# A change to a kernel

A Trainium2 kernel in raw Bass. Each change is traced through the code before it is run; then its result is given, and at the end why.

## The inputs

From the reference program:

~~~python
D_MODEL = 1024
BATCH = 1
SEQ = 1024
DEPTH = 1
HEAD_DIM = 64
N_Q_HEADS = 8
N_KV_HEADS = 2
ATTN_WIDTH = N_Q_HEADS * HEAD_DIM
KV_WIDTH = N_KV_HEADS * HEAD_DIM
CONV_WIDTH = D_MODEL - ATTN_WIDTH
MIX_WIDTH = ATTN_WIDTH + CONV_WIDTH
CONV_KERNEL = 31
WINDOW = 128
BLOCK = 128
ROPE_THETA = 10000.0
EPS = 1e-6
IN_WIDTH = ATTN_WIDTH + 2 * KV_WIDTH + ATTN_WIDTH + 2 * CONV_WIDTH + CONV_WIDTH
kernel_name = "hybrid_swa_sink_conformer_adaln"
_drawn_inputs = setup_inputs
def setup_inputs(seed: int = 0) -> dict:
    key = jax.random.key(seed)
    ks = jax.random.split(key, 16)
    f32 = jnp.float32
    n = lambda k, shape, s: jax.random.normal(k, shape, f32) * s
    return {
        "x": n(ks[0], (BATCH, SEQ, D_MODEL), 1.0),
        "c": n(ks[1], (BATCH, D_MODEL), 1.0),
        "w_ada": n(ks[2], (DEPTH, D_MODEL, 3 * D_MODEL), 0.5 * D_MODEL ** -0.5),
        "b_ada": n(ks[3], (DEPTH, 3 * D_MODEL), 0.02),
        "norm_w": 1.0 + n(ks[4], (DEPTH, D_MODEL), 0.02),
        "w_in": n(ks[5], (DEPTH, D_MODEL, IN_WIDTH), D_MODEL ** -0.5),
        "q_norm_w": 1.0 + n(ks[6], (DEPTH, HEAD_DIM), 0.02),
        "k_norm_w": 1.0 + n(ks[7], (DEPTH, HEAD_DIM), 0.02),
        "sinks": n(ks[8], (DEPTH, N_Q_HEADS), 0.5),
        "conv_w": n(ks[9], (DEPTH, CONV_KERNEL, CONV_WIDTH), CONV_KERNEL ** -0.5),
        "conv_b": n(ks[10], (DEPTH, CONV_WIDTH), 0.02),
        "ln_w": 1.0 + n(ks[11], (DEPTH, CONV_WIDTH), 0.02),
        "ln_b": n(ks[12], (DEPTH, CONV_WIDTH), 0.02),
        "w_out": n(ks[13], (DEPTH, MIX_WIDTH, D_MODEL), MIX_WIDTH ** -0.5),
    }
def setup_inputs(seed=0):
    import zlib
    import numpy as np
    out = dict(_drawn_inputs(seed))
    spreads = {}
    factors = {'b_ada': 7.04,
     'norm_w': 8.0,
     'q_norm_w': 8.0,
     'k_norm_w': 8.0,
     'sinks': 64.0,
     'conv_b': 26.486,
     'ln_w': 39.335,
     'ln_b': 40.595}
    for name, (base, spread) in spreads.items():
        noise = np.random.default_rng([zlib.crc32(name.encode()), seed]).standard_normal(out[name].shape)
        drawn = base * np.exp(spread * noise) if base else spread * noise
        out[name] = __import__('jax').numpy.asarray(drawn.astype(out[name].dtype))
    for name, factor in factors.items():
        out[name] = (out[name] * factor).astype(out[name].dtype)
    return out
~~~

## The kernel

This version passes the check below. Parts that the changes do not touch are left out, as marked.

~~~python
from contextlib import ExitStack
import numpy as np
import concourse.bass as bass
from concourse import mybir
F32 = mybir.dt.float32
F32R = mybir.dt.float32r
U8 = mybir.dt.uint8
ALU = mybir.AluOpType
ACT = mybir.ActivationFunctionType
AX = mybir.AxisListType
P = 128
D = 1024
S = 1024
HALF = 512
KT = D // P
NT = S // P
DH = 64
# ... lines 18 to 20 left out
TAPS = 31
PAD = TAPS - 1
ZW = S + 32
NCT = 4
EPS = 1e-6
FILL = -1.0e38
U = 256
Q0, K0, GA0, A0, G0, GB0 = 0, 512, 768, 1280, 1792, 2304
def build(nc, x, c, w_ada, b_ada, norm_w, w_in, q_norm_w, k_norm_w, sinks,
          conv_w, conv_b, ln_w, ln_b, w_out, rope_rows, out):
    base = 16512
    def at(name, shape, dtype, offset):
        return nc.alloc_sbuf_tensor_at(name, [P] + shape, dtype, offset=base + offset)
    H_AT, W_AT, RAW_AT, XG_AT, C_AT, S_AT = 0, 65536, 131072, 143360, 176128, 201216
    Z_AT = W_AT
    h = at("h", [2, KT, S], F32R, H_AT)
    wts = at("wts", [4, 2, KT, U], F32R, W_AT)
    sel0 = at("sel0", [NH, P], F32, Z_AT)
    pcur = [at("pcur0", [GRP, P], F32, Z_AT + 4096), at("pcur1", [GRP, P], F32, XG_AT + 24576)]
    pprev = [at("pprev0", [GRP, P], F32, Z_AT + 6144), at("pprev1", [GRP, P], F32, XG_AT + 26624)]
# ... lines 41 to 46 stand in the diff
    junk = at("junk", [D], F32, Z_AT + 6656)
    ada_acc = at("ada_acc", [2, 2, 2 * P], F32, Z_AT + 10752)
    gdiag = at("gdiag", [NT, P], F32, Z_AT + 8192)
    raw = at("raw", [3, 1024], F32, RAW_AT)
    xs = at("xs", [NT, D], F32, XG_AT)
    att = at("att", [NCT, S], F32, XG_AT)
    gb = at("gb", [NCT, S], F32, XG_AT + 16384)
    gacc = at("gacc", [D], F32, XG_AT + 16384)
    sel1 = at("sel1", [NH, P], F32, XG_AT + 16384 + 12288)
    xr = at("xr", [NT, D], F32, XG_AT)
    z = at("z", [NCT, ZW], F32, C_AT)
    cacc = at("cacc", [2, S], F32, C_AT + 4 * 4 * ZW)
    slab = at("slab", [3, KT, 2, P], F32, C_AT)
    lnbuf = at("lnbuf", [2, ZW], F32, C_AT + 2 * 4 * ZW)
    v = at("v", [5, P], F32, S_AT)
    qT = at("qT", [GRP, P], F32, S_AT + 2560)
    kT = at("kT", [2, P], F32, S_AT + 4608)
    ropr = at("ropr", [P], F32, S_AT + 5632)
    tab = at("tab", [2, 2, NKV, DH], F32, S_AT + 6144)
    gbc = at("gbc", [D], F32, S_AT)
    obuf = at("obuf", [2, HALF], F32, S_AT + 4096)
# ... lines 68 to 73 left out
    ident = small("ident", [P])
    ones = small("ones", [P])
# ... lines 76 to 81 left out
    mhalf = small("mhalf", [10])
    cact = small("cact", [KT])
    tiny = small("tiny", [12])
    ssx = small("ssx", [NT])
    rsx = small("rsx", [NT])
# ... lines 87 to 97 left out
    lnc = small("lnc", [4, NCT])
    assert spot[0] <= 229344 - base, spot[0]
    C_C, C_NW, C_SH, C_SC, C_GT, C_CB, C_LW, C_LB = 0, 8, 16, 24, 32, 40, 44, 48
    with ExitStack() as ctx:
        def psum(name, shape):
            return ctx.enter_context(nc.psum_tensor(name, [P] + shape, F32))
        def sem(name):
            return ctx.enter_context(nc.semaphore(name))
        pm = psum("pm", [3, HALF])
        ps = psum("ps", [2, HALF])
        tr = psum("tr", [2, HALF])
        pv = psum("pv", [HALF])
        s_vec, s_cw, s_bc = sem("s_vec"), sem("s_cw"), sem("s_bc")
        s_x = [sem(f"s_x{t}") for t in range(NT)]
        s_slab = [sem(f"s_slab{i}") for i in range(3)]
        s_raw = [sem(f"s_raw{i}") for i in range(3)]
        s_rope = sem("s_rope")
        s_xr = [sem(f"s_xr{t}") for t in range(NT)]
        s_out = sem("s_out")
        g_const, g_rsx, g_lo, g_tab = sem("g_const"), sem("g_rsx"), sem("g_lo"), sem("g_tab")
        g_rs, g_mask, g_rope = sem("g_rs"), sem("g_mask"), sem("g_rope")
        g_blk0, g_ylo, g_fin, g_link = sem("g_blk0"), sem("g_ylo"), sem("g_fin"), sem("g_link")
# ... lines 120 to 126 stand in the diff
        a_link = sem("a_link")
        d_cact, d_xn, d_ada, d_ab, d_hhi, d_hlo = sem("d_cact"), sem("d_xn"), sem("d_ada"), sem("d_ab"), sem("d_hhi"), sem("d_hlo")
        d_glu, d_conv, d_gp, d_gcol, d_ss, d_qn = sem("d_glu"), sem("d_conv"), sem("d_gp"), sem("d_gcol"), sem("d_ss"), sem("d_qn")
        d_cp, d_nmx, d_rden, d_gate, d_ya = sem("d_cp"), sem("d_nmx"), sem("d_rden"), sem("d_gate"), sem("d_ya")
        d_gdiag, d_s23, d_dm, d_var, d_ldiag, d_e, d_v, d_yb, d_o, d_link = (
            sem("d_gdiag"), sem("d_s23"), sem("d_dm"), sem("d_var"), sem("d_ldiag"), sem("d_e"), sem("d_v"),
            sem("d_yb"), sem("d_o"), sem("d_link"))
# ... lines 134 to 143 stand in the diff
        def transfers(u, p):
            src, c0 = units[u]
            if src is w_in:
                return 4 if GA0 <= c0 < A0 else 1
            return 2 if p == 0 else 1
        raw_due = []
        total = [0, 0, 0]
        for r, (kind, i) in enumerate(raws):
            total[r % 3] += 16 * (transfers(*pieces[i]) if kind == "w" else 1)
            raw_due.append(total[r % 3])
        def split_done(u, p=1):
            return pieces.index((u, p)) + 1
# ... lines 156 to 161 stand in the diff
            k0 = 0
            for vec, n in ((c, 8), (norm_w, 8), (b_ada, 24), (conv_b, 4), (ln_w, 4), (ln_b, 4)):
                sp.dma_start(vrows[k0:k0 + n, :], vec[0].rearrange("(r p) -> r p", p=P)).then_inc(s_vec, 16)
                k0 += n
            for t in range(4):
                sp.dma_start(xs[:, t, :], x[0, t * P:(t + 1) * P, :]).then_inc(s_x[t], 16)
            def load_raw(r):
                kind, i = raws[r]
                if r >= 3:
                    was, n = raws[r - 3]
                    sp.wait_ge(g_lo if was == "w" else d_gp, n + 1)
                dst = raw[:, r % 3, :]
                if kind == "g":
                    sp.dma_start(dst, w_ada[0, i * P:(i + 1) * P, 2 * D:3 * D]).then_inc(s_raw[r % 3], 16)
                    return
                u, p = pieces[i]
                src, c0 = units[u]
                if src is w_out and p == 0:
                    for g in range(NKV):
                        sp.dma_start(raw[g * DH:(g + 1) * DH, r % 3, :].rearrange("p (k n) -> p k n", k=4),
                                     src[0, g * 256:(g + 1) * 256, c0:c0 + U].rearrange("(k p) n -> p k n", p=DH)
# ... lines 183 to 195 left out
            def load_slab(k):
                if k >= 3:
                    sp.wait_ge(p_ada, k - 2)
# ... lines 199 to 205 left out
            sp.dma_start(cwrows[0:TAPS, :], conv_w[0]).then_inc(s_cw, 16)
# ... lines 207 to 210 left out
            sp.dma_start(wqk[:, 0, :], q_norm_w.to_broadcast([P, DH])).then_inc(s_bc, 16)
            sp.dma_start(wqk[:, 1, :], k_norm_w.to_broadcast([P, DH])).then_inc(s_bc, 16)
            sp.dma_start(snk[:, :], sinks.to_broadcast([P, NH])).then_inc(s_bc, 16)
            for k in range(3, KT):
                load_slab(k)
            for t in range(4, NT):
                sp.dma_start(xs[:, t, :], x[0, t * P:(t + 1) * P, :]).then_inc(s_x[t], 16)
            def load_rope(t):
                if t:
                    sp.wait_ge(g_tab, t)
                sp.dma_start(ropr[:, :], rope_rows[t * P:(t + 1) * P, :]).then_inc(s_rope, 16)
            r = 4
            while raws[r] != ("w", 12):
                load_raw(r)
                r += 1
            load_rope(0)
            load_raw(r)
            load_raw(r + 1)
            r += 2
            for t in range(1, NT):
                load_rope(t)
# ... lines 232 to 244 stand in the diff
                sp.dma_start(out[0, t * P:(t + 1) * P, n * HALF:(n + 1) * HALF],
                             xr[:, t, n * HALF:(n + 1) * HALF]).then_inc(s_out, 16)
            sp.wait_ge(s_out, 16 * 2 * NT)
        @block.gpsimd
        def _(gp):
            linked = [0]
            def link(ins):
                linked[0] += 1
                ins.then_inc(g_link, 1)
                gp.wait_ge(g_link, linked[0])
            gp.memset(ones[:, :], 1.0).then_inc(g_const, 1)
            gp.memset(mhalf[:, :], -0.5).then_inc(g_const, 1)
            gp.wait_ge(g_const, 2)
            gp.affine_select(out=ident[:, :], in_=ones[:, :], compare_op=ALU.is_equal, fill=0.0,
                             base=0, pattern=[[-1, P]], channel_multiplier=1).then_inc(g_const, 1)
            link(gp.affine_select(out=junk[:, 0:P], in_=ones[:, :], compare_op=ALU.is_gt, fill=0.0,
                                  base=0, pattern=[[1, P]], channel_multiplier=-1))
            gp.tensor_copy(later[:, :], junk[:, 0:P]).then_inc(g_const, 1)
            def rms_x(half):
                gp.wait_ge(a_ssx, 4 * half + 4)
                sl = slice(4 * half, 4 * half + 4)
                link(gp.tensor_scalar(tiny[:, 0:4], ssx[:, sl], 1.0 / D, EPS, ALU.mult, ALU.add))
                gp.tensor_tensor(rsx[:, sl], tiny[:, 0:4], mhalf[:, 0:4], ALU.pow).then_inc(g_rsx, 1)
            def w_lo(i):
                gp.wait_ge(a_hi, i + 1)
                slot, ks = whalf(i)
                gp.tensor_tensor(wts[:, slot, 1, ks, :],
                                 raw[:, raw_at["w", i] % 3, :].rearrange("p (k n) -> p k n", k=4),
                                 wts[:, slot, 0, ks, :].bitcast(F32), ALU.subtract).then_inc(g_lo, 1)
# ... lines 274 to 292 left out
            def rms_qk(t):
# ... lines 294 to 297 left out
                gp.tensor_tensor(rsq[:, :], tiny[:, 0:10], mhalf[:, :], ALU.pow).then_inc(g_rs, 1)
            def rope(t):
# ... lines 300 to 304 left out
                for i, part, grp, n in ((0, q, NKV, GRP), (1, k, 1, NKV)):
                    src = qk[:, part].rearrange("p (g j d) -> p g j d", g=grp, d=DH)
# ... lines 307 to 314 left out
                gp.tensor_tensor(rot1[:, :], rot1[:, :], rot2[:, :], ALU.add).then_inc(g_rope, 1)
# ... lines 316 to 327 left out
            for n in range(12):
# ... lines 329 to 335 left out
                if b2 == 0:
                    gp.wait_ge(a_sel, 2)
                    gp.affine_select(out=sel0[:, :, :], in_=sel0[:, :, :], compare_op=ALU.is_ge, fill=FILL,
                                     base=0, pattern=[[0, NH], [-1, P]], channel_multiplier=1).then_inc(g_blk0, 1)
                if n + 1 < NT:
                    tables(n + 1)
# ... lines 342 to 363 stand in the diff
                gp.wait_ge(s_xr[t], 16)
                sl = slice(n * HALF, (n + 1) * HALF)
                gp.tensor_tensor(xr[:, t, sl], xr[:, t, sl], obuf[:, i % 2, :], ALU.add).then_inc(g_fin, 1)
        @block.tensor
        def _(pe):
            pe.wait_ge(g_const, 4)
            pe.wait_ge(s_vec, 96)
            pe.transpose(pv[:, 0:52], vrows[0:52, :], ident[0:52, 0:52]).then_inc(p_rows, 1)
            def x_transposes(idx):
# ... lines 373 to 377 left out
                for t in range(4):
                    last = pe.transpose(tr[:, k % 2, t * P:(t + 1) * P], xs[:, 4 * half + t, k * P:(k + 1) * P], ident[:, :])
                last.then_inc(p_xT, 1)
            def ada_bank(k):
                return pv if k % 2 == 0 else ps[:, 1, :]
# ... lines 383 to 402 left out
            def channel_step(out, slot, col, half, k):
                sl = slice(half * HALF, (half + 1) * HALF)
# ... lines 405 to 415 left out
            for k in range(KT):
# ... lines 417 to 422 left out
                for bank, slot, col in early:
                    last = channel_step(bank, slot, col, 0, k)
                    if k == KT - 1:
                        last.then_inc(p_main, 1)
# ... lines 427 to 435 left out
            channel_tile(ps[:, 1, :], 1, 0, 1).then_inc(p_main, 1)
            channel_tile(pv[:, :], 0, 0, 1).then_inc(p_main, 1)
            pe.wait_ge(a_tanh, 1)
            channel_tile(pm[:, 0, :], 1, P, 1).then_inc(p_main, 1)
            pe.wait_ge(a_tanh, 2)
            channel_tile(pm[:, 1, :], 0, P, 1).then_inc(p_main, 1)
            def bank(i):
                return pm[:, (i - 6) % 3, :]
            def wait_bank(i):
# ... lines 445 to 451 left out
                elif j < 16:
                    pair, part = (j - 8) // 4, (j - 8) % 4
                    if part < 2:
                        pe.wait_ge(a_tanh, 4 + 2 * pair + part + 1)
                    else:
                        pe.wait_ge(d_glu, 4 + 2 * pair + part - 1)
# ... lines 458 to 462 left out
            for pair in range(2):
                for slot in (2, 0):
                    if pair == 0:
                        pe.wait_ge(g_lo, split_done(2 if slot == 2 else 3))
                    for half in range(2):
# ... lines 468 to 470 left out
                        last.then_inc(p_main, 1)
# ... lines 472 to 477 left out
            def transpose_qk(b):
# ... lines 479 to 487 left out
                pe.transpose(tr[:, 1, 0:P], rot1[:, 512:640], ident[:, :]).then_inc(p_T, 1)
            def scores(b, jj):
# ... lines 490 to 495 left out
                if 2 * (b - 1) + jj > 0:
                    pe.wait_ge(d_cp, 2 * (b - 1) + jj)
# ... lines 498 to 516 left out
            def times_v(b, g):
                pe.wait_ge(g_mask, 2 * b + g + 1)
                pe.wait_ge(a_v, b + 1)
                if b:
                    pe.wait_ge(a_att, b)
# ... lines 522 to 527 left out
                last.then_inc(p_PV, 1)
# ... lines 529 to 545 left out
            for t in range(NT):
                ts = slice(t * P, (t + 1) * P)
                for part in range(2):
                    i = 16 + 2 * t + part
                    for k in range(KT):
                        if t == 0 and part == 1 and k % 4 == 0:
                            pe.wait_ge(g_lo, split_done(6, k // 4))
                        attention_step(t, part * KT + k)
                        if k == 0:
                            wait_bank(i)
                        if part == 0:
                            o = bank(i).rearrange("p (s n) -> p s n", s=2)
                            w_hi, w_lo = wts[:, 2:4, 0, k, :], wts[:, 2:4, 1, k, :]
                        else:
                            o = bank(i)[:, 0:256]
                            w_hi, w_lo = wts[:, 1, 0, k, :], wts[:, 1, 1, k, :]
                        x_hi, x_lo = h[:, 0, k, ts], h[:, 1, k, ts]
                        pe.matmul(o, x_hi, w_hi, start=(k == 0), stop=False)
                        pe.matmul(o, x_hi, w_lo, start=False, stop=False)
                        last = pe.matmul(o, x_lo, w_hi, start=False, stop=(k == KT - 1))
                    last.then_inc(p_main, 1)
            def gate_row():
                pe.wait_ge(d_gdiag, 1)
                pe.wait_ge(a_pt, 2 * NT)
# ... lines 570 to 626 stand in the diff
                                         start=True, stop=True)
                    last.then_inc(p_bc, 1)
            for i in range(2 * NT):
                if i >= 5:
                    pe.wait_ge(d_o, i - 4)
# ... lines 632 to 639 stand in the diff
        def _(act):
            linked = [0]
            def link(ins):
                linked[0] += 1
                ins.then_inc(a_link, 1)
                act.wait_ge(a_link, linked[0])
            act.wait_ge(p_rows, 1)
            act.activation(cols[:, :], pv[:, 0:52], ACT.Copy).then_inc(a_cols, 1)
            act.wait_ge(a_cols, 1)
            act.activation(cact[:, :], cols[:, C_C:C_C + KT], ACT.Tanh, scale=0.5).then_inc(a_cols, 1)
            def sum_x(t):
# ... lines 651 to 653 left out
                act.activation(junk[:, :], xs[:, t, :], ACT.Square, accum_out=ssx[:, t:t + 1]).then_inc(a_ssx, 1)
            def w_hi(i):
# ... lines 656 to 658 left out
                if free[u]:
                    act.wait_ge(p_main, free[u])
                slot, ks = whalf(i)
                act.activation(wts[:, slot, 0, ks, :], raw[:, r % 3, :].rearrange("p (k n) -> p k n", k=4),
                               ACT.Copy).then_inc(a_hi, 1)
            def modulate(idx):
# ... lines 665 to 670 left out
                act.activation(h32[:, idx % 2, :], tr[:, idx % 2, :], ACT.Identity, scale=modA[:, k:k + 1],
                               bias=modB[:, k:k + 1]).then_inc(a_h32, 1)
# ... lines 673 to 678 left out
            act.activation(cw[:, :, :], pv[:, 64:192].rearrange("p (i t) -> p i t", t=32)[:, :, 0:TAPS], ACT.Copy,
                           scale=0.5).then_inc(a_cols, 1)
# ... lines 681 to 688 left out
            def tanh_g(i, half, src, use):
                act.wait_ge(p_main, use + 1)
                act.activation(z[:, i, PAD + half * HALF:PAD + (half + 1) * HALF], src, ACT.Tanh,
                               scale=0.5).then_inc(a_tanh, 1)
# ... lines 693 to 709 left out
            def squares_v(t):
                act.wait_ge(p_main, 16 + 2 * t + 2)
# ... lines 712 to 714 left out
                if t >= 5:
                    act.wait_ge(p_PV, 2 * (t - 4) + 2)
# ... lines 717 to 720 left out
                act.activation(v[:, t % 5, :], bank(17 + 2 * t)[:, P:2 * P], ACT.Copy, scale=0.5).then_inc(a_v, 1)
            def copy_pt(b, g):
                act.wait_ge(p_PT, 2 * b + g + 1)
                if b:
                    act.wait_ge(p_PV, 2 * b + g - 1)
                act.activation(pcur[g][:, :, :], tr[:, g, :].rearrange("p (j n) -> p j n", j=GRP), ACT.Copy).then_inc(a_pt, 1)
# ... lines 727 to 737 left out
            def copy_qk(b):
# ... lines 739 to 742 left out
                act.activation(kT[:, b % 2, :], tr[:, 1, 0:P], ACT.Copy).then_inc(a_qT, 1)
            def copy_scores(b, jj):
# ... lines 745 to 748 left out
                src = ps[:, :, :].rearrange("p g (j s n) -> p (g j) s n", j=2, s=2)[:, :, b % 2, :]
                act.activation(s[:, 4 * jj:4 * jj + 4, :], src, ACT.Copy).then_inc(a_sel, 1)
# ... lines 751 to 756 left out
            def copy_att(b):
                act.wait_ge(p_PV, 2 * b + 2)
                act.activation(att[:, :, b * P:(b + 1) * P], pv[:, :].rearrange("p (j n) -> p j n", j=GRP),
                               ACT.Copy).then_inc(a_att, 1)
            def tanh_gate(m, half):
                i = 32 + 2 * m + half
                act.wait_ge(p_main, i + 1)
                if m < NCT:
                    if m == 0:
                        act.wait_ge(d_gcol, 1)
                    if m == 2:
                        act.wait_ge(p_PV, 16)
# ... lines 769 to 771 left out
                else:
                    if m > NCT:
                        act.wait_ge(d_ya, 2 * (m - NCT - 1) + half + 1)
                    dst = obuf[:, half, :]
                act.activation(dst, bank(i), ACT.Tanh, scale=0.5).then_inc(a_tanh, 1)
            for n in range(16):
# ... lines 778 to 793 left out
                if 0 <= b4 < NT:
                    copy_att(b4)
                if n == 11:
                    tanh_gate(2, 0)
                    tanh_gate(2, 1)
                if 0 <= b3 < NT:
                    normalize(b3)
                if 0 <= b2 < NT:
                    copy_scores(b2, 1)
                if n >= 8 and n != 10:
                    tanh_gate(n - 8, 0)
                if 7 <= n < 11:
                    w_hi(2 * n)
                    w_hi(2 * n + 1)
                if n == 12:
                    w_hi(22)
                    w_hi(23)
                if n == 13:
                    act.wait_ge(p_gbc, 1)
                    act.wait_ge(p_PV, 16)
# ... lines 814 to 844 stand in the diff
            def link(ins):
                linked[0] += 1
                ins.then_inc(d_link, 1)
                dve.wait_ge(d_link, linked[0])
            dve.wait_ge(a_cols, 2)
            link(dve.scalar_tensor_tensor(out=cact[:, :], in0=cact[:, :], scalar=1.0, in1=cols[:, C_C:C_C + KT],
                                          op0=ALU.add, op1=ALU.mult))
            dve.tensor_scalar(cact[:, :], cact[:, :], 0.5, None, ALU.mult).then_inc(d_cact, 1)
            dve.tensor_scalar(bs1[:, :], cols[:, C_SC:C_SC + KT], 1.0, None, ALU.add)
            for i, (c0, f) in enumerate(((C_LW, 0.5), (C_LB, 0.5), (C_LW, 0.25), (C_LB, 0.25))):
                last = dve.tensor_scalar(lnc[:, i, :], cols[:, c0:c0 + NCT], f, None, ALU.mult)
            last.then_inc(d_cact, 1)
            def normalize_x(t):
                dve.tensor_scalar(xs[:, t, :], xs[:, t, :], rsx[:, t:t + 1], None, ALU.mult).then_inc(d_xn, 1)
            def ada_sums(k):
# ... lines 860 to 864 left out
                for i in range(3):
                    for ch in range(2):
                        ct = 3 * ch + i
                        acc = ada_acc[:, k % 2, ch, :]
                        src = slab[:, k % 3, ct, :, :].rearrange("p a n -> p (a n)")
                        if i == 0:
                            ins = dve.tensor_scalar(acc, src, cact[:, ct:ct + 1], None, ALU.mult)
                        else:
                            dve.wait_ge(d_ada, 6 * k + 2 * i + ch - 1)
                            ins = dve.scalar_tensor_tensor(out=acc, in0=src, scalar=cact[:, ct:ct + 1], in1=acc,
                                                           op0=ALU.mult, op1=ALU.add)
                        ins.then_inc(d_ada, 1)
            def ada_finish(k):
                dve.wait_ge(p_ada, k + 1)
                b = pv if k % 2 == 0 else ps[:, 1, :]
                dve.scalar_tensor_tensor(out=modA[:, k:k + 1], in0=b[:, 1:2], scalar=bs1[:, k:k + 1],
                                         in1=cols[:, C_NW + k:C_NW + k + 1], op0=ALU.add, op1=ALU.mult).then_inc(d_ab, 1)
                dve.tensor_tensor(modB[:, k:k + 1], b[:, 0:1], cols[:, C_SH + k:C_SH + k + 1], ALU.add).then_inc(d_ab, 1)
            def split_h(idx):
                half, k = idx // KT, idx % KT
                sl = slice(half * HALF, (half + 1) * HALF)
                dve.wait_ge(a_h32, idx + 1)
                dve.tensor_copy(h[:, 0, k, sl], h32[:, idx % 2, :]).then_inc(d_hhi, 1)
                dve.wait_ge(d_hhi, idx + 1)
                dve.tensor_tensor(h[:, 1, k, sl], h32[:, idx % 2, :], h[:, 0, k, sl].bitcast(F32),
                                  ALU.subtract).then_inc(d_hlo, 1)
# ... lines 891 to 909 left out
            def glu(i, half, src, use, n_tanh):
                dve.wait_ge(p_main, use + 1)
                dve.wait_ge(a_tanh, n_tanh)
                sl = slice(PAD + half * HALF, PAD + (half + 1) * HALF)
                dve.scalar_tensor_tensor(out=z[:, i, sl], in0=z[:, i, sl], scalar=1.0, in1=src,
                                         op0=ALU.add, op1=ALU.mult).then_inc(d_glu, 1)
            done = [0]
            def conv(n):
                for s in range(done[0], done[0] + n):
                    g, j = s // TAPS, s % TAPS
                    if j == 0:
                        dve.wait_ge(d_link, linked[0])
                        dve.wait_ge(d_glu, 4 * g + 4)
                        if g == 1:
                            dve.wait_ge(d_conv, 2 * TAPS)
                    for e in range(2):
                        i = 2 * g + e
                        acc = cacc[:, e, :] if g == 0 else z[:, e, 0:S]
                        src = z[:, i, j:j + S]
                        if j == 0:
                            ins = dve.tensor_scalar(acc, src, cw[:, i, 0:1], cols[:, C_CB + i:C_CB + i + 1],
                                                    ALU.mult, ALU.add)
                        else:
                            dve.wait_ge(d_conv, 2 * s + e - 1)
                            ins = dve.scalar_tensor_tensor(out=acc, in0=src, scalar=cw[:, i, j:j + 1], in1=acc,
                                                           op0=ALU.mult, op1=ALU.add)
                        ins.then_inc(d_conv, 1)
                done[0] += n
# ... lines 938 to 940 left out
            glu(0, 1, pv[:, :], 5, 3)
            glu(1, 1, pm[:, 1, :], 7, 4)
            def gate_sum(i):
                r = raw_at["g", i]
                dve.wait_ge(s_raw[r % 3], raw_due[r])
                if i == 0:
                    dve.wait_ge(p_xT, 16)
                    ins = dve.tensor_scalar(gacc[:, :], raw[:, r % 3, :], cact[:, i:i + 1], None, ALU.mult)
                else:
                    dve.wait_ge(d_gp, i)
                    ins = dve.scalar_tensor_tensor(out=gacc[:, :], in0=raw[:, r % 3, :], scalar=cact[:, i:i + 1],
                                                   in1=gacc[:, :], op0=ALU.mult, op1=ALU.add)
                ins.then_inc(d_gp, 1)
            conv(2)
            for i in range(4):
                gate_sum(i)
                conv(1)
            glu(2, 0, pm[:, (10 - 6) % 3, :], 10, 5)
            conv(1)
            gate_sum(4)
            glu(2, 1, pm[:, (11 - 6) % 3, :], 11, 6)
# ... lines 962 to 968 stand in the diff
            dve.wait_ge(p_gcol, 1)
            dve.tensor_tensor(gcol[:, :], tr[:, 0, 0:KT], cols[:, C_GT:C_GT + KT], ALU.add).then_inc(d_gcol, 1)
            def bank(i):
                return pm[:, (i - 6) % 3, :]
            def sum_squares(t):
                dve.wait_ge(a_v, t + 1)
                if t:
                    dve.wait_ge(g_rs, t)
                dve.tensor_reduce(ssq[:, :], rot2[:, :].rearrange("p (h d) -> p h d", d=DH), AX.X, ALU.add).then_inc(d_ss, 1)
            def normalize_qk(t):
                dve.wait_ge(g_rs, t + 1)
                heads = qk[:, :].rearrange("p (h d) -> p h d", d=DH)
                dve.tensor_tensor(heads, heads, rsq[:, :].unsqueeze(2).to_broadcast([P, NH + NKV, DH]),
                                  ALU.mult).then_inc(d_qn, 1)
            def previous_keys(b, jj):
                s = sel1 if b % 2 else sel0
                dve.wait_ge(a_sel, 2 * b + jj + 1)
                src = ps[:, :, :].rearrange("p g (j s n) -> p (g j) s n", j=2, s=2)[:, :, 1 - b % 2, :]
                dve.copy_predicated(s[:, 4 * jj:4 * jj + 4, :], later[:, :].unsqueeze(1).to_broadcast([P, 4, P]),
                                    src).then_inc(d_cp, 1)
            def row_max(b):
# ... lines 990 to 992 left out
                else:
                    dve.wait_ge(d_cp, 2 * b)
                if b:
                    dve.wait_ge(a_exp, b)
                link(dve.tensor_reduce(nmx[:, b % 2, :], s[:, :, :], AX.X, ALU.max, negate=True))
                m = nmx[:, b % 2, :].rearrange("p (jj g jh) -> p jj g jh", jj=2, g=NKV)
                link(dve.tensor_tensor(m, m, nsnk[:, :].rearrange("p (g jj jh) -> p jj g jh", g=NKV, jj=2), ALU.min))
                dve.tensor_tensor(sdiff[:, :].rearrange("p (jj g jh) -> p jj g jh", jj=2, g=NKV), m,
                                  snk[:, :].rearrange("p (g jj jh) -> p jj g jh", g=NKV, jj=2), ALU.add).then_inc(d_nmx, 1)
            def denominators(b):
# ... lines 1003 to 1005 left out
                link(dve.tensor_tensor(psum_p[:, :], psum_p[:, :], esink[:, :], ALU.add))
                dve.reciprocal(rden[:, :], psum_p[:, :]).then_inc(d_rden, 1)
            def gate(m, half):
                i = 32 + 2 * m + half
                sl = slice(half * HALF, (half + 1) * HALF)
                dve.wait_ge(a_tanh, 8 + 2 * m + half + 1)
                dst = gb[:, m, sl] if m < NCT else obuf[:, half, :]
                dve.scalar_tensor_tensor(out=dst, in0=dst, scalar=1.0, in1=bank(i), op0=ALU.add,
                                         op1=ALU.mult).then_inc(d_gate, 1)
                if m >= NCT:
                    j = m - NCT
# ... lines 1017 to 1078 stand in the diff
                dve.wait_ge(p_out, i + 1)
                if i >= 2:
                    dve.wait_ge(g_fin, i - 1)
                dve.tensor_tensor(obuf[:, i % 2, :], obanks[i % 5], gbc[:, n * HALF:(n + 1) * HALF],
                                  ALU.mult).then_inc(d_o, 1)
def rope_table():
    inv = (10000.0 ** (-np.arange(0, DH, 2) / DH)).astype(np.float32)
    ang = np.arange(S, dtype=np.float32)[:, None] * inv[None, :]
# ... lines 1087 to 1090 left out
def kernel(**inputs):
# ... lines 1092 to 1097 left out
    args.append(nc.dram_tensor("out_0", (1, S, D), F32, kind="ExternalOutput").ap())
    build(nc, *args)
    return run_bass_kernel_spmd(nc, [arrays], core_ids=[0]).results[0]["out_0"]
~~~

## The check

Each version is built for the chip and then run in the instruction-level simulator with its race detector on. The run must end, and the outputs must be finite and agree with the reference within bounds. A version can fail by a data race, a semaphore race, a deadlock, NaN or inf, wrong values, a read of memory that it has not written, or a refusal by the build. The simulator fills memory that was never written with NaN and refuses most reads of bytes that still belong to an earlier tile.

## Change 1, to the kernel above

~~~diff
--- before.py
+++ after.py
@@ -41,6 +41,8 @@
     qk = at("qk", [10 * DH], F32, Z_AT + 8192)
     rot1 = at("rot1", [10 * DH], F32, Z_AT + 10752)
     rot2 = at("rot2", [10 * DH], F32, Z_AT + 13312)
+    lnA = at("lnA", [S], F32, Z_AT)
+    lnB = at("lnB", [S], F32, Z_AT + 4096)
     vrows = at("vrows", [P], F32, Z_AT)
     cwrows = at("cwrows", [512], F32, Z_AT + 512)
     h32 = at("h32", [2, HALF], F32, Z_AT + 2560)
@@ -120,7 +122,8 @@
         g_s01, g_rstd = sem("g_s01"), sem("g_rstd")
         p_rows, p_xT, p_ada, p_main = sem("p_rows"), sem("p_xT"), sem("p_ada"), sem("p_main")
         p_gcol, p_gbc, p_T, p_S, p_PT, p_PV = sem("p_gcol"), sem("p_gbc"), sem("p_T"), sem("p_S"), sem("p_PT"), sem("p_PV")
-        p_mean, p_var, p_bc, p_out = sem("p_mean"), sem("p_var"), sem("p_bc"), sem("p_out")
+        p_mean, p_sq, p_var, p_bc, p_out = sem("p_mean"), sem("p_sq"), sem("p_var"), sem("p_bc"), sem("p_out")
+        a_lv = sem("a_lv")
         a_cols, a_ssx, a_h32, a_hi, a_tanh = sem("a_cols"), sem("a_ssx"), sem("a_h32"), sem("a_hi"), sem("a_tanh")
         a_v, a_pt, a_exp, a_qT, a_sel = sem("a_v"), sem("a_pt"), sem("a_exp"), sem("a_qT"), sem("a_sel")
         a_pn, a_att, a_yhi, a_gbc, a_sq, a_ty = sem("a_pn"), sem("a_att"), sem("a_yhi"), sem("a_gbc"), sem("a_sq"), sem("a_ty")
@@ -134,10 +137,10 @@
         units = [(w_in, A0), (w_in, G0), (w_in, G0 + U), (w_in, A0 + U), (w_in, Q0), (w_in, Q0 + U), (w_in, K0),
                  (w_in, GB0), (w_in, GB0 + U), (w_in, GA0), (w_in, GA0 + U),
                  (w_out, U), (w_out, 0), (w_out, 2 * U), (w_out, 3 * U)]
-        slots = [1, 2, 3, 1, 2, 3, 1, 2, 3, 1, 2, 3, 0, 1, 2]
+        slots = [1, 2, 3, 1, 2, 3, 1, 2, 3, 1, 2, 3, 1, 0, 2]
         used = [8, 8, 14, 16, 31, 31, 32, 36, 40, 44, 48]
         free = [0, 0, 0, used[0], used[1], used[2], used[3], used[4], used[5], used[6], used[7],
-                used[8], 0, used[9], used[10]]
+                used[8], used[9], 0, used[10]]
         pieces = [(0, 0), (1, 0), (0, 1), (1, 1)] + [(u, p) for u in range(2, len(units)) for p in range(2)]
         raws = [("w", i) for i in range(10)] + [("g", i) for i in range(KT)] + [("w", i) for i in range(10, len(pieces))]
         raw_at = {key: r for r, key in enumerate(raws)}
@@ -156,6 +159,11 @@
         def whalf(i):
             u, p = pieces[i]
             return slots[u], slice(4 * p, 4 * p + 4)
+        y_order = [(k, half) for k0 in (0, NCT) for half in range(2) for k in range(k0, k0 + NCT)]
+        def y_src(k, sl):
+            return att[:, k, sl] if k < NCT else gb[:, k - NCT, sl]
+        conv_out = [cacc[:, 0, :], cacc[:, 1, :], z[:, 0, 0:S], z[:, 1, 0:S]]
+        sq = [lnbuf[:, 0, 0:S], lnbuf[:, 1, 0:S], lnA[:, :], lnB[:, :]]
         block = ctx.enter_context(nc.Block())
         @block.sync
         def _(sp):
@@ -232,13 +240,10 @@
             while r < len(raws):
                 load_raw(r)
                 r += 1
-                if raws[r - 1] == ("w", 27):
-                    for t in range(4):
-                        sp.wait_ge(g_ylo, 4)
+                if raws[r - 1] == ("w", 28):
+                    for t in range(NT):
+                        sp.wait_ge(g_ylo, 4 + t % 4 + 1 + (8 if t >= 4 else 0))
                         sp.dma_start(xr[:, t, :], x[0, t * P:(t + 1) * P, :]).then_inc(s_xr[t], 16)
-            for t in range(4, NT):
-                sp.wait_ge(g_ylo, t + 1)
-                sp.dma_start(xr[:, t, :], x[0, t * P:(t + 1) * P, :]).then_inc(s_xr[t], 16)
             for i in range(2 * NT):
                 sp.wait_ge(g_fin, i + 1)
                 t, n = i % NT, i // NT
@@ -342,22 +347,21 @@
                 if 7 <= n < 11:
                     w_lo(2 * n)
                     w_lo(2 * n + 1)
+            gp.wait_ge(d_conv, 2 * TAPS)
+            gp.wait_ge(p_PV, 16)
+            gp.tensor_tensor(lnA[:, :], cacc[:, 0, :], cacc[:, 1, :], ALU.add).then_inc(g_s01, 1)
             for i in range(22, 26):
                 w_lo(i)
-            def y_lo(k, src):
-                gp.wait_ge(a_yhi, k + 1)
-                gp.tensor_tensor(h[:, 1, k, :], src, h[:, 0, k, :].bitcast(F32), ALU.subtract).then_inc(g_ylo, 1)
-            gp.wait_ge(d_conv, 4 * TAPS)
-            gp.tensor_tensor(lnbuf[:, 0, 0:S], cacc[:, 0, :], cacc[:, 1, :], ALU.add).then_inc(g_s01, 1)
-            for j in range(NCT):
-                y_lo(j, att[:, j, :])
+            gp.wait_ge(d_var, 1)
+            link(gp.tensor_scalar(tiny[:, 0:8], ssx[:, :], 1.0 / (512 * 32), EPS, ALU.mult, ALU.add))
+            gp.tensor_tensor(rsx[:, :], tiny[:, 0:8], mhalf[:, 0:8], ALU.pow).then_inc(g_rstd, 1)
+            for i, (k, half) in enumerate(y_order):
+                gp.wait_ge(a_yhi, i + 1)
+                sl = slice(half * HALF, (half + 1) * HALF)
+                gp.tensor_tensor(h[:, 1, k, sl], y_src(k, sl), h[:, 0, k, sl].bitcast(F32),
+                                 ALU.subtract).then_inc(g_ylo, 1)
             for i in range(26, 30):
                 w_lo(i)
-            gp.wait_ge(d_var, 1)
-            link(gp.tensor_scalar(tiny[:, 0:8], ssx[:, :], 1.0 / 512, EPS, ALU.mult, ALU.add))
-            gp.tensor_tensor(rsx[:, :], tiny[:, 0:8], mhalf[:, 0:8], ALU.pow).then_inc(g_rstd, 1)
-            for i in range(NCT):
-                y_lo(NCT + i, gb[:, i, :])
             for i in range(2 * NT):
                 gp.wait_ge(d_o, i + 1)
                 t, n = i % NT, i // NT
@@ -570,57 +574,71 @@
                 for half in range(2):
                     last = pe.matmul(tr[:, half, :], ones[:, :], gdiag[:, 4 * half:4 * half + 4, :], start=True, stop=True)
                 last.then_inc(p_gbc, 1)
+            def ln_mean():
+                pe.wait_ge(g_s01, 1)
+                pe.wait_ge(d_s23, 1)
+                pe.wait_ge(d_cp, 14)
+                for half in range(2):
+                    sl = slice(half * HALF, (half + 1) * HALF)
+                    pe.matmul(ps[:, half, :], ones[:, :], lnA[:, sl], start=True, stop=False)
+                    last = pe.matmul(ps[:, half, :], ones[:, :], lnB[:, sl], start=False, stop=True)
+                last.then_inc(p_mean, 1)
+            def ln_squares():
+                pe.wait_ge(a_sq, NCT)
+                pe.wait_ge(d_dm, NCT)
+                for half in range(2):
+                    sl = slice(half * HALF, (half + 1) * HALF)
+                    for ct in range(NCT):
+                        last = pe.matmul(ps[32 * ct:32 * ct + 32, half, :], ones[:, 0:32], sq[ct][:, sl],
+                                         start=True, stop=True)
+                last.then_inc(p_sq, 1)
+            def ln_var():
+                pe.wait_ge(a_lv, 1)
+                pe.wait_ge(a_att, NT)
+                for t in range(NT):
+                    last = pe.matmul(pv[:, t:t + 1], lnA[:, t * P:(t + 1) * P], ones[:, 0:1], start=True, stop=True)
+                last.then_inc(p_var, 1)
             for m in range(2 * NCT):
                 n = NT + m
                 for half in range(2):
                     i = 32 + 2 * m + half
                     for k in range(KT):
                         attention_step(n, half * KT + k)
-                        if m == 5 and half == 0 and k == 0:
+                        if (m, half, k) == (5, 0, 0):
                             gate_row()
+                        if (m, half, k) == (6, 0, 0):
+                            ln_mean()
+                        if (m, half, k) == (7, 0, 0):
+                            ln_squares()
+                        if (m, half, k) == (7, 1, 0):
+                            ln_var()
                         if k == 0:
                             wait_bank(i)
                         if half == 0 and m % 2 == 0 and k % 4 == 0:
                             pe.wait_ge(g_lo, split_done(7 + m // 2, k // 4))
                         last = channel_step(bank(i), (1 + m // 2) % 3, (m % 2) * P, half, k)
                     last.then_inc(p_main, 1)
-            pe.wait_ge(g_s01, 1)
-            pe.wait_ge(d_s23, 1)
-            pe.wait_ge(d_cp, 14)
-            for half in range(2):
-                sl = slice(half * HALF, (half + 1) * HALF)
-                for i in range(2):
-                    last = pe.matmul(ps[:, half, :], ones[:, :], lnbuf[:, i, sl], start=(i == 0), stop=(i == 1))
-            last.then_inc(p_mean, 1)
             obanks = [tr[:, 0, :], tr[:, 1, :], pm[:, 0, :], pm[:, 1, :], pm[:, 2, :]]
             def out_step(i, k):
                 t, n = i % NT, i // NT
                 ts = slice(t * P, (t + 1) * P)
                 o = obanks[i % 5].rearrange("p (s n) -> p s n", s=2)
-                w = [wts[:, 0:4:3, part, k, :] if n == 0 else wts[:, 1:3, part, k, :] for part in range(2)]
+                w = [wts[:, (1 - n):4:2, part, k, :] for part in range(2)]
                 pe.matmul(o, h[:, 0, k, ts], w[0], start=(k == 0), stop=False)
                 pe.matmul(o, h[:, 0, k, ts], w[1], start=False, stop=False)
                 return pe.matmul(o, h[:, 1, k, ts], w[0], start=False, stop=(k == KT - 1))
+            def wait_y(k, half):
+                pe.wait_ge(g_ylo, y_order.index((k, half)) + 1)
             pe.wait_ge(g_lo, split_done(12))
+            pe.wait_ge(a_gbc, 1)
             for i in range(5):
-                if i == 0:
-                    pe.wait_ge(a_gbc, 1)
-                elif i >= 2:
+                if i >= 2:
                     pe.wait_ge(d_gate, 14 + i - 2)
                 for k in range(NCT):
-                    if i == 0:
-                        pe.wait_ge(g_ylo, k + 1)
+                    if i % 4 == 0:
+                        wait_y(k, i // 4)
                     out_step(i, k)
                 if i == 1:
-                    for ct in range(NCT):
-                        pe.wait_ge(a_sq, ct + 1)
-                        if ct == 0:
-                            pe.wait_ge(a_att, NT)
-                        for t in range(NT):
-                            last = pe.matmul(pv[:, t:t + 1], lnbuf[:, ct % 2, t * P:(t + 1) * P], ones[:, 0:1],
-                                             start=(ct == 0 and t == 0), stop=(ct == NCT - 1), skip_group_check=True)
-                        last.then_inc(p_var, 1)
-                if i == 3:
                     pe.wait_ge(d_ldiag, 1)
                     for half in range(2):
                         last = pe.matmul(ps[:, half, :], ones[:, :], lnbuf[:, 0, half * HALF:(half + 1) * HALF],
@@ -632,8 +650,8 @@
                 if i == NT:
                     pe.wait_ge(g_lo, split_done(14))
                 for k in range(NCT if i < 5 else 0, KT):
-                    if i == 0:
-                        pe.wait_ge(g_ylo, k + 1)
+                    if i in (0, 4) and k >= NCT:
+                        wait_y(k, i // 4)
                     last = out_step(i, k)
                 last.then_inc(p_out, 1)
         @block.scalar
@@ -814,31 +832,40 @@
                     act.activation(gbc[:, :].rearrange("p (a n) -> p a n", a=2), tr[:, :, :], ACT.Copy).then_inc(a_gbc, 1)
                     w_hi(24)
                     w_hi(25)
+                    for ct in range(NCT):
+                        act.wait_ge(d_dm, ct + 1)
+                        if ct == 2:
+                            act.wait_ge(p_mean, 1)
+                        act.activation(sq[ct], conv_out[ct], ACT.Square).then_inc(a_sq, 1)
+                if n == 14:
+                    act.wait_ge(p_sq, 1)
+                    act.activation(lnA[:, :].rearrange("p (a n) -> p a n", a=2), ps[:, :, :], ACT.Copy).then_inc(a_lv, 1)
+            def y_hi(i):
+                k, half = y_order[i]
+                sl = slice(half * HALF, (half + 1) * HALF)
+                if i < 8:
+                    act.wait_ge(d_ya, 2 * k + half + 1)
+                    act.wait_ge(p_main, 47 + half)
+                else:
+                    act.wait_ge(d_yb, i - 7)
+                act.activation(h[:, 0, k, sl], y_src(k, sl), ACT.Copy).then_inc(a_yhi, 1)
+            for i in range(4):
+                y_hi(i)
             tanh_gate(7, 1)
-            def y_hi(k, src):
-                act.activation(h[:, 0, k, :], src, ACT.Copy).then_inc(a_yhi, 1)
-            act.wait_ge(p_main, 48)
-            for j in range(NCT):
-                act.wait_ge(d_ya, 2 * j + 2)
-                y_hi(j, att[:, j, :])
-            conv_out = [cacc[:, 0, :], cacc[:, 1, :], z[:, 0, 0:S], z[:, 1, 0:S]]
-            for ct in range(NCT):
-                act.wait_ge(d_dm, ct + 1)
-                if ct == 0:
-                    act.wait_ge(p_mean, 1)
-                if ct >= 2:
-                    act.wait_ge(p_var, ct - 1)
-                act.activation(lnbuf[:, ct % 2, 0:S], conv_out[ct], ACT.Square).then_inc(a_sq, 1)
+            for i in range(4, 8):
+                y_hi(i)
+            for i in range(8):
+                ct, sl = i % NCT, slice((i // NCT) * HALF, (i // NCT + 1) * HALF)
+                act.wait_ge(d_e, i + 1)
+                if i >= 2:
+                    act.wait_ge(d_yb, i - 1)
+                act.activation(sq[1 + 2 * (i % 2)][:, 0:HALF], conv_out[ct][:, sl], ACT.Tanh, scale=lnc[:, 0, ct:ct + 1],
+                               bias=lnc[:, 1, ct:ct + 1]).then_inc(a_ty, 1)
+                if i >= 1:
+                    y_hi(8 + i - 1)
+            y_hi(15)
             for i in range(26, 30):
                 w_hi(i)
-            for ct in range(NCT):
-                act.wait_ge(d_e, ct + 1)
-                if ct >= 1:
-                    act.wait_ge(d_yb, ct)
-                act.activation(lnbuf[:, 1, 0:S], conv_out[ct], ACT.Tanh, scale=lnc[:, 0, ct:ct + 1],
-                               bias=lnc[:, 1, ct:ct + 1]).then_inc(a_ty, 1)
-                act.wait_ge(d_yb, ct + 1)
-                y_hi(NCT + ct, gb[:, ct, :])
         @block.vector
         def _(dve):
             linked = [0]
@@ -962,7 +989,7 @@
             for i in range(5, 8):
                 conv(1)
                 gate_sum(i)
-            conv(2)
+            conv(1)
             glu(3, 0, pm[:, (14 - 6) % 3, :], 14, 7)
             conv(2)
             glu(3, 1, pm[:, (15 - 6) % 3, :], 15, 8)
@@ -1017,62 +1044,81 @@
                     dve.wait_ge(d_gate, 2 * m + half + 1)
                     dve.wait_ge(a_att, NT)
                     dve.tensor_tensor(att[:, j, sl], att[:, j, sl], obuf[:, half, :], ALU.mult).then_inc(d_ya, 1)
-            plan = [3, 3, 1, 1, 1, 1, 1, 1, 1, 1, 1, 1, 3, 3, 0, 0]
-            rest = 2 * TAPS - done[0]
+            def taps(n):
+                conv(min(n, 2 * TAPS - done[0]))
+            def s23():
+                dve.wait_ge(d_conv, 4 * TAPS)
+                dve.wait_ge(p_PV, 16)
+                dve.tensor_tensor(lnB[:, :], conv_out[2], conv_out[3], ALU.add).then_inc(d_s23, 1)
+            def minus_mean():
+                dve.wait_ge(p_mean, 1)
+                for ct in range(NCT):
+                    dve.scalar_tensor_tensor(out=conv_out[ct], in0=ps[:, :, :].rearrange("p a n -> p (a n)"),
+                                             scalar=-1.0 / 512, in1=conv_out[ct], op0=ALU.mult,
+                                             op1=ALU.add).then_inc(d_dm, 1)
+            def variances():
+                dve.wait_ge(p_var, 1)
+                dve.tensor_copy(ssx[:, :], pv[:, 0:NT]).then_inc(d_var, 1)
+                dve.wait_ge(g_rstd, 1)
+                dve.tensor_tensor(lnbuf[:, 0, 0:S].rearrange("p (t n) -> p t n", t=NT),
+                                  ident[:, :].unsqueeze(1).to_broadcast([P, NT, P]),
+                                  rsx[:, :].unsqueeze(2).to_broadcast([P, NT, P]), ALU.mult).then_inc(d_ldiag, 1)
             for n in range(16):
                 t, b2, b3 = n - 1, n - 2, n - 3
+                if n == 0:
+                    taps(3)
+                if n >= 13:
+                    taps(1)
                 if n == 11:
                     gate(2, 0)
                 if n > 8:
                     gate(n - 9, 1)
                 if 0 <= t < NT:
-                    conv(min(1, 2 * TAPS - done[0]))
+                    taps(1)
                     sum_squares(t)
-                    conv(min(1, 2 * TAPS - done[0]))
+                    taps(1)
                     normalize_qk(t)
+                taps(1)
                 if 0 <= b3 < NT:
                     denominators(b3)
                 if 0 <= b2 < NT:
                     if b2:
                         previous_keys(b2, 0)
-                    conv(min(1, 2 * TAPS - done[0]))
+                    taps(1)
                     if b2:
                         previous_keys(b2, 1)
                     row_max(b2)
+                if n >= 10:
+                    taps(2)
+                if n == 14:
+                    minus_mean()
                 if n >= 8 and n != 10:
                     gate(n - 8, 0)
-                conv(min(plan[n], 2 * TAPS - done[0]))
                 if n == 12:
                     dve.wait_ge(p_PT, 16)
                     dve.wait_ge(g_rope, NT)
                     dve.wait_ge(p_T, NT)
                     dve.tensor_tensor(gdiag[:, :, :], ident[:, :].unsqueeze(1).to_broadcast([P, KT, P]),
                                       gcol[:, :].unsqueeze(2).to_broadcast([P, KT, P]), ALU.mult).then_inc(d_gdiag, 1)
-            conv(2 * TAPS - done[0])
+                if n == 13:
+                    conv(2 * TAPS - done[0])
+                    s23()
             gate(7, 1)
-            conv_out = [cacc[:, 0, :], cacc[:, 1, :], z[:, 0, 0:S], z[:, 1, 0:S]]
-            dve.wait_ge(d_conv, 4 * TAPS)
-            dve.tensor_tensor(lnbuf[:, 1, 0:S], conv_out[2], conv_out[3], ALU.add).then_inc(d_s23, 1)
-            dve.wait_ge(p_mean, 1)
-            for ct in range(NCT):
-                dve.scalar_tensor_tensor(out=conv_out[ct], in0=ps[:, :, :].rearrange("p a n -> p (a n)"),
-                                         scalar=-1.0 / 512, in1=conv_out[ct], op0=ALU.mult, op1=ALU.add).then_inc(d_dm, 1)
-            dve.wait_ge(p_var, NCT)
-            dve.tensor_copy(ssx[:, :], pv[:, 0:NT]).then_inc(d_var, 1)
-            dve.wait_ge(g_rstd, 1)
-            dve.tensor_tensor(lnbuf[:, 0, 0:S].rearrange("p (t n) -> p t n", t=NT),
-                              ident[:, :].unsqueeze(1).to_broadcast([P, NT, P]),
-                              rsx[:, :].unsqueeze(2).to_broadcast([P, NT, P]), ALU.mult).then_inc(d_ldiag, 1)
+            variances()
             dve.wait_ge(p_bc, 1)
-            for ct in range(NCT):
-                e = conv_out[ct]
-                dve.wait_ge(a_sq, ct + 1)
-                dve.tensor_tensor(e, e, ps[:, :, :].rearrange("p a n -> p (a n)"), ALU.mult).then_inc(d_e, 1)
-                dve.wait_ge(a_ty, ct + 1)
+            def normed(i):
+                e, sl = conv_out[i % NCT], slice((i // NCT) * HALF, (i // NCT + 1) * HALF)
+                dve.tensor_tensor(e[:, sl], e[:, sl], ps[:, i // NCT, :], ALU.mult).then_inc(d_e, 1)
+            normed(0)
+            for i in range(8):
+                ct, sl = i % NCT, slice((i // NCT) * HALF, (i // NCT + 1) * HALF)
+                if i < 7:
+                    normed(i + 1)
+                e, ty = conv_out[ct][:, sl], sq[1 + 2 * (i % 2)][:, 0:HALF]
+                dve.wait_ge(a_ty, i + 1)
                 link(dve.tensor_scalar(e, e, lnc[:, 2, ct:ct + 1], lnc[:, 3, ct:ct + 1], ALU.mult, ALU.add))
-                link(dve.scalar_tensor_tensor(out=lnbuf[:, 1, 0:S], in0=lnbuf[:, 1, 0:S], scalar=1.0, in1=e,
-                                              op0=ALU.add, op1=ALU.mult))
-                dve.tensor_tensor(gb[:, ct, :], gb[:, ct, :], lnbuf[:, 1, 0:S], ALU.mult).then_inc(d_yb, 1)
+                link(dve.scalar_tensor_tensor(out=ty, in0=ty, scalar=1.0, in1=e, op0=ALU.add, op1=ALU.mult))
+                dve.tensor_tensor(gb[:, ct, sl], gb[:, ct, sl], ty, ALU.mult).then_inc(d_yb, 1)
             obanks = [tr[:, 0, :], tr[:, 1, :], pm[:, 0, :], pm[:, 1, :], pm[:, 2, :]]
             for i in range(2 * NT):
                 n = i // NT
~~~

### Trace

1. Hunks in the diff's order.
 - Names: `lnA` at Z_AT..+4096 and `lnB` at Z_AT+4096..+8192.
 - Semaphores `p_sq` and `a_lv` added.
 - `slots`/`free`: unit 12 moves to slot 1, unit 13 to slot 0.
 - `y_order`, `y_src`, `conv_out`, `sq` defined.
 - sync: `xr` loads follow piece 28 and wait on new `g_ylo` counts.
 - gpsimd: the s01 sum into `lnA` before `w_lo(22)`, then rstd, then 16 half-row `y_lo` steps.
 - tensor: `ln_mean`, `ln_squares`, `ln_var` inside the m loop (`ps`, `pv`); `out_step` slot slices and y waits change.
 - scalar: squares inside `n == 13`, `ps` copied to `lnA` in `n == 14`, y_hi and tanh by halves.
 - vector (early): `conv(2)` becomes `conv(1)`.
 - vector (loop): taps spread, `minus_mean` in `n == 14`, `s23` in `n == 13`, then variances and normed halves.

2. Slots. `wts` slot 0 spans Z_AT..+16384, so `lnA` and `lnB` lie inside it. Units are 7→2, 8→3, 9→1, 10→2, 11→3, 12→1, 13→0, 14→2. Unit 12 waits `used[9]` = 44; unit 9 serves m=4,5, whose last step is i=43, count 44. Unit 14 waits 48, after m=7. Unit 13 has `free` 0: can its writes hit live `lnB`? `w_hi(26)` follows `y_hi(15)`, which waits d_yb ≥ 8, after the last `ty` read. Closed. `out_step` takes `1:4:2` = slots 1,3 (units 12, 11) for n=0 and `0:4:2` = slots 0,2 for n=1. These match.

3. Reuse of scratch. `lnA` covers `sel0` (8·128·4 = 4096 bytes); `lnB` covers `pcur0` and `pprev0`. Could attention still read them? Both writers wait `p_PV, 16`, the last PV product (2·7+2). Those products follow the exponentials of the scores, which follow the maxima, and they read pcur0 and pprev0 themselves. `gdiag`, at +8192, is untouched. Closed on the printed lines.

4. Sums. `gp.wait_ge(d_conv, 2 * TAPS)`: group 0 makes 31 taps of two increments, 62 = 2·31, and then `cacc` is complete. `s23` waits 124, all taps. Vector taps before the loop: 2+4+1+3+1+2 = 13. The rest run in the loop, the last of them at n=13. Can gpsimd block here? Its loop has already done `w_lo(14..21)`, so g_lo reaches 22, enough for units 9 and 10 at m=4 and m=6. Tensor can reach p_PV 16 without `w_lo(22)`.

5. `ln_mean` at (6,0,0) waits g_s01, d_s23 and `d_cp, 14`. Vector reaches `s23` at n=13 after `gate(4,1)` and `gate(5,0)`, i = 41 and 42. Tensor computed both before m=6. `previous_keys` waits a_sel up to 16, so d_cp 14 also covers the scalar reads of `ps`. p_mean therefore rises.

6. `ln_squares` geometry: `ps[32 * ct:32 * ct + 32, half, :]` with `ones[:, 0:32]` gives 32 output rows starting at 0, 32, 64, 96. The Trainium skill's TensorE page on packing small matmuls allows those column tiles. Each `start=True` clears only its own quadrant of the bank, and nothing accumulates. Summing 128 rows gives 32 copies of the total, and the divisor is 512·32. Values agree. `ln_var` uses eight finished one-column groups; later starts clear bits, not data.

7. Scalar queue around the squares. At n=13 the printed order is `tanh_gate(n - 8, 0)` = (5,0), then `p_gbc` and `p_PV` waits, the `gbc` copy, `w_hi(24)`, `w_hi(25)`, then
`act.wait_ge(d_dm, ct + 1)` with ct=0.
The p_gbc wait is met: `gate_row` stands at (5,0,0), and vector writes `gdiag` at n=12. `w_hi(24)` needs p_main 44, which is i=43 and comes before `ln_mean`. So scalar arrives at the wait for d_dm ≥ 1.

8. Who raises d_dm? Only `minus_mean`, called on vector in `if n == 14`. Before it in the same iteration stands `if n > 8: gate(n - 9, 1)`, which is gate(5,1). Its first wait is `dve.wait_ge(a_tanh, 8 + 2 * m + half + 1)` = 8+10+1+1 = 20. The question is whether scalar has raised a_tanh to 20 before it parks at d_dm.

9. Count of a_tanh. The GLU phase gives 8. The gate increments in order are (0,0)=9, (0,1)=10, (1,0)=11, (1,1)=12, (2,0)=13, (2,1)=14, (3,0)=15, (3,1)=16, (4,0)=17, (4,1)=18, (5,0)=19, (5,1)=20. The calls for half 1, other than m=2 and m=7, are in lines left out at the top of the scalar loop body. Their place can be bounded. Every line from `copy_att` to the loop's end is printed, and after `tanh_gate(n - 8, 0)` there is no other tanh. `gate` and the bank rotation use the order (m,0), (m,1), and `tanh_gate(7, 1)` stands after the loop, following (7,0) at n=15. Hence (5,1) falls in the head of iteration n=14, as `tanh_gate(n - 9, 1)`, matching vector's `gate(n - 9, 1)`. At the d_dm wait in n=13 scalar has given 19.

10. The cycle:
 - Scalar, n=13: waits d_dm ≥ 1.
 - Vector, n=14: waits a_tanh ≥ 20 in gate(5,1), ahead of `minus_mean`.
 - The increment to 20 is tanh_gate(5,1), on scalar behind the d_dm wait.

 Could another engine raise either? No printed instruction outside `tanh_g` and `tanh_gate` increments a_tanh, and d_dm has the single producer. The Trainium skill's PSUM page gives the scalar and vector queues as strict FIFO, so neither passes its blocked wait. Before the change the d_dm waits came after the last tanh_gate, and `minus_mean`'s work after `gate(7, 1)`, so no such cycle existed.

11. Does tensor help? After `ln_mean` it goes on to i=44, whose bank (44−6)%3 = 2 was last used by 41, already gated. i=45 reuses 42's bank. i=46, at m=7, stands behind `ln_squares`, which waits a_sq 4 and d_dm 4; both are stuck. Tensor stops as well. Gpsimd finishes `w_lo(25)` and then waits for d_var. Sync's later loads wait too.

12. Remaining places, briefly.
 - `ln_var` waits a_lv, raised at scalar n=14 after p_sq; it depends on the step above.
 - `y_hi` for i<8 waits `p_main, 47 + half`: half 0 of `h` was last read by i=46, half 1 by i=47. Correct.
 - `xr[t]` for t<4 lies in `att` row t (4096 bytes each) and waits g_ylo 5+t. `y_order` gives att k=t half 1 at count 4+t+1. Correct.
 - t=4 waits 13, `gb` row 0 half 1 at index 12. Correct.
 - `ty` alternates lnbuf 1 and lnB. The write at i waits d_yb i−1, the release of i−2. Correct.

13. Weighing. No race was found ahead of the stall, and the later counts fit. The fault met first is the circular wait of step 10, independent of timing, since every wait involved is for an increment behind the other. The one reservation is that the half-1 tanh calls are not printed, though their place follows from the order of a_tanh counts and the printed tail. The forecast is a hang: scalar stuck at d_dm ≥ 1, vector at a_tanh ≥ 20, tensor at a_sq ≥ 4.

Verdict before the run: it deadlocks (chance of passing: 7 in 100).

### Result

The version deadlocked.

~~~text
DeadlockException: Deadlock detected!
simulate(): machine quiescent with 20 timeline(s) still parked — deadlock:
  core 0 I-2440: parked on SemWait { wait: SyncWait { sync_type: semaphore, id: 170, ant_name: Some("a_sq"), wait_mode: sem_ge_imm, wait_value: Some(4), wait_reg: None }, receive_overhead_ns: 12 }
  core 0 I-255: parked on SemWait { wait: SyncWait { sync_type: semaphore, id: 135, ant_name: Some("g_ylo"), wait_mode: sem_ge_imm, wait_value: Some(5), wait_reg: None }, receive_overhead_ns: 0 }
  core 0 I-3491: parked on SemWait { wait: SyncWait { sync_type: semaphore, id: 192, ant_name: Some("d_dm"), wait_mode: sem_ge_imm, wait_value: Some(1), wait_reg: None }, receive_overhead_ns: 8 }
  core 0 I-4294: parked on SemWait { wait: SyncWait { sync_type: semaphore, id: 160, ant_name: Some("a_tanh"), wait_mode: sem_ge_imm, wait_value: Some(20), wait_reg: None }, receive_overhead_ns: 7 }
  core 0 I-611: parked on SemWait { wait: SyncWait { sync_type: semaphore, id: 193, ant_name: Some("d_var"), wait_mode: sem_ge_imm, wait_value: Some(1), wait_reg: None }, receive_overhead_ns: 35 }
[cut]
~~~

## Trying a fix

Step 10 found this: the parked `d_dm` ≥ 1 is scalar's square loop at n=13, `a_tanh` ≥ 20 is vector's gate(5,1), `a_sq` ≥ 4 is `ln_squares`; `d_var` and `g_ylo` follow. The cut list agrees. The squares must follow tanh_gate(5,1), hence iteration 14.

~~~diff
--- before.py
+++ after.py
@@ -833,4 +833,5 @@
                     w_hi(24)
                     w_hi(25)
+                if n == 14:
                     for ct in range(NCT):
                         act.wait_ge(d_dm, ct + 1)
@@ -838,5 +839,4 @@
                             act.wait_ge(p_mean, 1)
                         act.activation(sq[ct], conv_out[ct], ACT.Square).then_inc(a_sq, 1)
-                if n == 14:
                     act.wait_ge(p_sq, 1)
                     act.activation(lnA[:, :].rearrange("p (a n) -> p a n", a=2), ps[:, :, :], ACT.Copy).then_inc(a_lv, 1)
~~~

Scalar now gives the tanh for (5,1) and (6,0) before the squares. The latter needs p_main 45, and i=44 waits for nothing from the squares. Vector then passes gate(5,1), `minus_mean` raises `d_dm`, and tensor reaches `ln_squares` after i=45, whose bank gate(5,0) freed. Counts are unchanged. The remaining risk is a race or build refusal that the stall hid, perhaps in the 32-row column tiles or the reuse of `lnA` and `lnB`. Chance of passing: 82 in 100.

The patched version passed the check.

The run confirms that the stall is gone and the check passes; the patched version was not run on a chip. The patch cures the cycle and changes no wait's semaphore or count, only where the waits stand on scalar. It also puts the squares behind `tanh_gate(6, 0)`, which the cycle did not require. Moving `minus_mean` ahead of gate(5,1) on vector is another place to mend, untested, so the squares must follow tanh_gate(5,1) only while vector's order stays as it is. The forecast's bank freeing rests partly on left-out lines of `wait_bank`.

## Why change 1 failed

An in-order queue issues nothing past a blocked wait, so two queues that each wait for an increment behind the other's wait never move. The code supplies the cycle, and the Trainium skill's PSUM page calls both queues strict FIFO. Before the change, the squares and the mean subtraction stood after the last `tanh_gate` and the last `gate` on their queues. The semaphores are real, so a chip would hang too (not run).

The trace in hindsight. Steps 7 to 10 decided it, and they hold. The recount agrees: 8 tanh increments from the GLU phase and 11 more from (0,0) to (5,0). Step 9 inferred the place of the half-1 tanh calls, which stand in left-out lines at the loop's head. The message and the passing run of the patched version fit that placement. Step 11's forecast of tensor, gpsimd and sync stalling was borne out, and no second fault showed behind the first.

To carry over. When work is moved into an unrolled software pipeline shared by in-order queues, find for each new wait the increments that its producer itself waits for, directly or through other queues. Those that the waiting queue gives must stand ahead of the new wait. A wait in iteration 13 on work issued in iteration 14 closes a cycle if that work sits behind a wait for a later step of the first queue.
